# A change to a kernel

A Trainium2 kernel in Tile. Each change is traced through the code before it is run; then its result is given, and at the end why.

## The inputs

From the reference program:

~~~python
D_MODEL = 1024
BATCH = 1
SEQ = 256
DEPTH = 2
CTX_LEN = 256
GRID_W = 64
HEAD_DIM = 64
MIX_W = D_MODEL
A_HEADS = D_MODEL // (4 * HEAD_DIM)
A_DK = HEAD_DIM // 2
A_DV = HEAD_DIM
A_W = A_HEADS * HEAD_DIM
B_HEADS = 3 * D_MODEL // (8 * HEAD_DIM)
B_KV_HEADS = 2
B_W = B_HEADS * HEAD_DIM
B_KV_W = B_KV_HEADS * HEAD_DIM
C_HEADS = 3 * D_MODEL // (8 * HEAD_DIM)
C_W = C_HEADS * HEAD_DIM
WIN_H = 8
WIN_W = 16
Q_BLOCK = 128
ROPE_THETA = 10000.0
EPS = 1e-6
SPLIT_SIZES = (A_W, A_W, A_W, A_W, B_W, B_KV_W, B_KV_W, B_W, C_W, C_W, C_W, C_W)
IN_W = sum(SPLIT_SIZES)
N_MIXERS = 2
RMS_EPS = 1e-6
LN_EPS = 1e-5
GMLP_EXPAND = 2
GMLP_WIDTH = GMLP_EXPAND * D_MODEL
GMLP_CHUNK = 128
GMLP_GROUPS = 8
GMLP_GROUP_WIDTH = GMLP_WIDTH // GMLP_GROUPS
HEADS_PER_GROUP = D_MODEL // HEAD_DIM
DILATED_GROUPS = ((128, 1), (512, 4), (2048, 16))
N_DIL_GROUPS = len(DILATED_GROUPS)
ATTN_WIDTH = HEADS_PER_GROUP * HEAD_DIM
ATTN_BLOCK = 128
N_A_LAYERS = (DEPTH + 1) // 2
def setup_inputs(seed=0):
    out = dict(first_inputs(seed))
    for name, value in second_inputs(seed + 1).items():
        if name != "x":
            out[name + "_2"] = value
    return out
def setup_inputs(seed=0):
    import zlib
    import numpy as np
    out = dict(_drawn_inputs(seed))
    spreads = {}
    factors = {'norm_g': 4.282,
     'b_ada': 4.317,
     'diff_q_norm': 8.0,
     'diff_k_norm': 8.0,
     'lambda_q1': 5.256,
     'lambda_k1': 7.892,
     'lambda_q2': 8.0,
     'lambda_k2': 8.0,
     'diff_subln': 6.096,
     'gqa_q_norm': 8.0,
     'gqa_k_norm': 8.0,
     'nat_q_norm': 8.0,
     'nat_k_norm': 8.0,
     'nat_rpb': 8.0,
     'a_ln_b_2': 30.265,
     'norm_post_2': 4.885,
     'a_ln_g_2': 8.0,
     'a_b_s_2': 4.253}
    for name, (base, spread) in spreads.items():
        noise = np.random.default_rng([zlib.crc32(name.encode()), seed]).standard_normal(out[name].shape)
        drawn = base * np.exp(spread * noise) if base else spread * noise
        out[name] = jnp.asarray(drawn.astype(out[name].dtype))
    for name, factor in factors.items():
        out[name] = (out[name] * factor).astype(out[name].dtype)
    return out
~~~

## The kernel

This version passes the check below. Parts that the changes do not touch are left out, as marked.

~~~python
import math
from contextlib import ExitStack
import numpy as np
import concourse.bass as bass
import concourse.tile as tile
from concourse import mybir
from concourse.masks import make_identity
from concourse._compat import with_exitstack
F32 = mybir.dt.float32
F32R = mybir.dt.float32r
F16 = mybir.dt.float16
BF16 = mybir.dt.bfloat16
AF = mybir.ActivationFunctionType
ALU = mybir.AluOpType
AX = mybir.AxisListType
PSUM = bass.MemoryType.PSUM
P = 128
D = 1024
KC = D // P
EPS = 1e-6
LN_EPS = 1e-5
NEG = -1.0e30
BANKS = {"pj": 3, "sc": 2, "tr": 2}
NW, NRAW, NEARLY = 8, 3, 12
PSCALE = 2.0**14
PLAIN = ("", "", "", "")
HALF = ("", "g", "", "g")
MOST = ("g", "g", "", "g")
KINDS = ("A", "A", "B", "B", "C", "C", "C")
YCOL = (0, 128, 256, 448, 640, 768, 896)
class Line:
    def __init__(self):
        self.t = 0.0
        self.tasks = []
        self.free = {}
    def add(self, gen, delay=0.0, after=()):
        task = {"gen": gen, "at": self.t + delay, "delay": delay, "after": list(after), "done": None}
        self.tasks.append(task)
        return task
    def spend(self, us):
        self.t += us
    def at(self, task):
        if any(d["done"] is None for d in task["after"]):
            return None
        return max([task["at"]] + [d["done"] + task["delay"] for d in task["after"]])
    def step(self, task):
        try:
            d = next(task["gen"])
            task["after"] = []
            task["at"] = self.t + d
        except StopIteration:
            task["done"] = self.t
            self.tasks.remove(task)
    def poll(self):
        while True:
            for task in self.tasks:
                at = self.at(task)
                if at is not None and at <= self.t:
                    break
            else:
                return
            self.step(task)
    def finish(self, *tasks):
        while [x for x in (tasks or self.tasks) if x["done"] is None]:
            at, _, task = min(
                (self.at(x), i, x) for i, x in enumerate(self.tasks) if self.at(x) is not None
            )
            self.t = max(self.t, at)
            self.step(task)
    def take(self, what, n, of):
        held = self.free.setdefault(what, [0.0] * of)
        held.sort()
        if held[n - 1] > self.t:
            return False
        held[:n] = [math.inf] * n
        return True
    def give(self, what, n, later=0.0):
        held = self.free[what]
        for _ in range(n):
            held[held.index(math.inf)] = self.t + later
@with_exitstack
def tile_kernel(ctx, tc, a, out):
    nc = tc.nc
    per = ctx.enter_context(tc.tile_pool(name="per", bufs=1))
    wpool = ctx.enter_context(tc.tile_pool(name="wpool", bufs=1))
    sm = ctx.enter_context(tc.tile_pool(name="sm", bufs=1))
    hpool = ctx.enter_context(tc.tile_pool(name="hpool", bufs=1))
    scr = ctx.enter_context(tc.tile_pool(name="scr", bufs=1))
    psum = ctx.enter_context(tc.tile_pool(name="psum", bufs=1, space=PSUM))
    ident = per.tile([P, P], F32, name="ident")
    make_identity(nc, ident)
    mhalf = per.tile([P, 8], F32, name="mhalf")
    nc.gpsimd.memset(mhalf, -0.5)
    xs = per.tile([P, 2, D], F32, name="xs")
    ccol = per.tile([P, KC, 2], F32, name="ccol")
    gcols = per.tile([P, 2, KC], F32, name="gcols")
    nc.sync.dma_start(ccol, a["ccol"])
    nc.sync.dma_start(gcols, a["gcols"])
    line = Line()
    def urgent(n):
        def deco(f):
            def g(*p, **k):
                with tc.high_priority(n):
                    return f(*p, **k)
            return g
        return deco
    stage = [wpool, NRAW]
    def load_raw(src, q):
        pool, n = stage
        raw = pool.tile([P, 2, 512], F32, tag="raw", bufs=n, name="raw")
        w = src.shape[2]
        nk = 1024 // w
        flat = raw.rearrange("p k c -> p (k c)").rearrange("p (k c) -> p k c", c=w)
        nc.sync.dma_start(flat, src[:, nk * q : nk * q + nk, :])
        return raw
    def load_piece(src, q, how=""):
# ... lines 117 to 119 left out
        raw = load_raw(src, q)
        hi = wpool.tile([P, 2, 512], F32R, tag="whi", bufs=NW, name="whi")
        lo = wpool.tile([P, 2, 512], F32R, tag="wlo", bufs=NW, name="wlo")
# ... lines 123 to 132 left out
    def load_w(src, how=PLAIN):
        return [c for q in range(src.shape[2] // P) for c in load_piece(src, q, how[q])]
    def mm3(ps, act, tb, w, c0, c1, k0=0, first=True, last=True, ks=range(KC)):
        ahi, alo = act
        for k in ks:
            whi, wlo = w[k]
            h = ahi[:, k0 + k, tb * P : (tb + 1) * P]
            l = alo[:, k0 + k, tb * P : (tb + 1) * P]
            st = first and k == 0
            en = last and k == KC - 1
            nc.tensor.matmul(ps, h, whi[:, c0:c1], start=st, stop=False)
            nc.tensor.matmul(ps, l, whi[:, c0:c1], start=False, stop=False)
            nc.tensor.matmul(ps, h, wlo[:, c0:c1], start=False, stop=en)
            line.spend(3 * (0.0135 + max(c1 - c0, 240) / 2400))
            line.poll()
    def rstd_of(ss, n, scale, eps, tag):
        ms = sm.tile([P, 8], F32, tag=tag + "m", bufs=4, name="ms")
        nc.gpsimd.tensor_scalar(ms[:, :n], ss, scale, eps, ALU.mult, ALU.add)
        rs = sm.tile([P, 8], F32, tag=tag + "r", bufs=4, name="rs")
        nc.gpsimd.tensor_tensor(rs[:, :n], ms[:, :n], mhalf[:, :n], ALU.pow)
        return rs[:, :n]
    def s512(name):
        return scr.tile([P, 512], F32, tag="s512", bufs=3, name=name)
    def bank(tag, name, shape=(P, 512)):
        return psum.tile(list(shape), F32, tag=tag, bufs=BANKS[tag], name=name)
    po_bank = psum.tile([P, 2, 2, P], F32, name="po_bank")
    po_next = [0]
    def po_slot():
        po_next[0] ^= 1
        return po_bank[:, po_next[0]]
    def x_act():
        return tuple(hpool.tile([P, KC, 256], F32R, tag=f"hx{t}", name=f"hx{t}") for t in "hl")
    def row_rstd(x, vec=False):
        ss = sm.tile([P, 2], F32, tag="hss", bufs=4, name="hss")
        for hf in range(2):
            junk = scr.tile([P, 512], BF16, tag="sq", bufs=1, name="junk")
            xh = x[:, hf * 512 : (hf + 1) * 512]
            if vec:
                nc.vector.tensor_tensor_reduce(junk, xh, xh, 1.0, 0.0, ALU.mult, ALU.add, ss[:, hf : hf + 1])
            else:
                nc.scalar.activation(junk, xh, AF.Square, accum_out=ss[:, hf : hf + 1])
        sst = sm.tile([P, 1], F32, tag="hst", bufs=4, name="hst")
        nc.vector.tensor_tensor(sst, ss[:, 0:1], ss[:, 1:2], ALU.add)
        return rstd_of(sst, 1, 1.0 / D, EPS, "h")
    def make_h_half(x, rs, hf, t, act, gcol, scol):
        hi, lo = act
        xh = s512("xh")
        nc.vector.tensor_scalar(xh, x[:, hf * 512 : (hf + 1) * 512], rs, None, ALU.mult)
        ps = bank("tr", "hps", (P, 4, P))
        for j in range(4):
            nc.tensor.transpose(ps[:, j, :], xh[:, j * P : (j + 1) * P], ident)
        hf32 = s512("hf32").rearrange("p (c q) -> p c q", c=4)
        for j in range(4):
            k = 4 * hf + j
            g, b = gcol[:, k : k + 1], scol[:, k : k + 1]
            if j >= 2:
                nc.vector.tensor_scalar(hf32[:, j, :], ps[:, j, :], g, b, ALU.mult, ALU.add)
            else:
                nc.scalar.activation(hf32[:, j, :], ps[:, j, :], AF.Identity, scale=g, bias=b)
# ... lines 192 to 209 left out
    def row_halves(t, src):
        nc.sync.dma_start(t, src.partition_broadcast(P))
        return [t[:, hf * 512 : (hf + 1) * 512] for hf in range(2)]
    def y_to_act(c, tb, act, scale):
        hi, lo = act
        n = len(c)
        ps = bank("tr", "yps", (P, 4, P))
        for i, (src, _) in enumerate(c):
            nc.tensor.transpose(ps[:, i, :], src, ident)
        c0 = c[0][1]
        t = slice(tb * P, (tb + 1) * P)
        nc.scalar.mul(hi[:, c0 : c0 + n, t], ps[:, :n, :], scale)
        nc.vector.scalar_tensor_tensor(
            lo[:, c0 : c0 + n, t], ps[:, :n, :], scale, hi[:, c0 : c0 + n, t].bitcast(F32), ALU.mult, ALU.subtract
        )
    def split_v(dst, src, wk, eng=nc.vector):
        w = src.shape[-1]
        of = lambda t: t.rearrange("p (n m d) -> p n m d", m=dst.shape[2], d=64)
        v1, v2, v3 = (dst[:, :, :, i, :] for i in range(3))
        nc.scalar.copy(v1, of(src))
        r1 = of(wk.tile([P, 256], F32, tag="vr", bufs=1, name="vr")[:, :w])
        eng.tensor_tensor(r1, of(src), v1, ALU.subtract)
        nc.gpsimd.tensor_copy(v2, r1)
        nc.gpsimd.tensor_tensor(v3, r1, v2, ALU.subtract)
    @urgent(400)
    def softmax_t(pss, n, nm, sign, z, wk):
        nch = n // P
        pe = wk.tile([P, n], F32, tag="pe", bufs=2, name="pe")
# ... lines 238 to 243 left out
        for zz in zs[1:]:
            nc.gpsimd.tensor_tensor(z, z, zz, ALU.add)
        pp = wk.tile([P, 2, n], F16, tag="pp", bufs=2, name="pp")
        nc.scalar.mul(pp[:, 0, :], pe, PSCALE)
        nc.vector.scalar_tensor_tensor(pp[:, 1, :], pe, PSCALE, pp[:, 0, :], ALU.mult, ALU.subtract)
        pt = wk.tile([P, 2, nch, P], F16, tag="pt", bufs=3, name="pt")
        nc.sync.dma_start_transpose(
            out=pt.rearrange("p a c q -> p (a c) q"), in_=pp.rearrange("p a n -> p (a n)")
        )
        return pt
    @urgent(40)
    def scores(units):
        for i in range(3):
            for o, q, k in units:
                nc.tensor.matmul(o, q[i == 2], k[i == 1], start=(i == 0), stop=(i == 2))
    @urgent(80)
    def pv(ps, pt, vs):
        n = len(vs)
        for i, v in enumerate(vs):
            v = v.rearrange("p t d -> p (t d)")
            nc.tensor.matmul(ps, pt[:, 0, i, :], v[:, 0:128], start=(i == 0), stop=False)
            nc.tensor.matmul(ps[:, 64:128], pt[:, 0, i, :], v[:, 128:192], start=False, stop=False)
            nc.tensor.matmul(ps, pt[:, 1, i, :], v[:, 0:128], start=False, stop=(i == n - 1))
    def small(w, tag, bufs=4):
        return sm.tile([P, w], F32, tag=tag, bufs=bufs, name=tag)
    def first_block():
        with ExitStack() as st:
            pool = lambda name, **k: st.enter_context(tc.tile_pool(name=name, **k))
# ... lines 272 to 274 left out
            x1d = dr.tile([2, P, D], F32, name="x1d")
            def act_tiles(strm):
                if strm == "x":
                    return x_act()
                return tuple(hp.tile([P, KC, 256], F32R, tag=f"h{strm}{t}", name=f"h{strm}{t}") for t in "hl")
            H = {"x": act_tiles("x"), "c": act_tiles("c")}
            yc = [hp.tile([P, D], F32, name=f"yc{tb}") for tb in range(2)]
            ytok = [xs[:, 0, :], xs[:, 1, :], yc[0], yc[1]]
            consts = {}
            bcol = tb_.tile([P, 2, 3, KC], F32, name="bcol")
            nc.sync.dma_start(bcol, a["bcol"])
            nc.gpsimd.tensor_scalar(bcol[:, :, 1, :], bcol[:, :, 1, :], 1.0, None, ALU.add)
            th = tb_.tile([P, KC, 2], F32, name="cth")
            nc.scalar.activation(th, ccol, AF.Tanh, scale=0.5)
            csil = tb_.tile([P, KC, 2], F32, name="csil")
            nc.vector.scalar_tensor_tensor(csil, th, 1.0, ccol, ALU.add, ALU.mult)
            nc.vector.tensor_scalar(csil, csil, 0.5, None, ALU.mult)
            cst = tb_.tile([P, KC, 32], F32, name="cst")
            nc.vector.memset(cst, 0.0)
            nc.vector.tensor_copy(cst[:, :, 0:2], csil)
            sel = tb_.tile([P, 2], F32, name="sel")
            nc.vector.tensor_reduce(
                sel, ident.rearrange("p (a b) -> p b a", a=4)[:, 0:2, :], AX.X, ALU.add
            )
            mcol = [tb_.tile([P, 3, 2, KC], F32, name=f"mcol{l}") for l in range(2)]
            def ada(l, s):
                ps = bank("sc" if l == 0 and s < 4 else "pj", "adaps")
                for q in range(4):
                    raw = load_raw(a["w_ada"][l, s], q)
# ... lines 304 to 315 left out
                nc.vector.tensor_tensor(
                    o, cps, bcol[:, l, s // 2, k].unsqueeze(2).to_broadcast([P, 4, 2]), ALU.add
                )
                if s // 2 == 1:
# ... lines 320 to 322 left out
            def h_halves(l, blks, rstds, hfs):
                for hf in hfs:
                    for blk in blks:
                        act, i = (H["x"], 0) if blk < 2 else (H["c"], 1)
                        make_h_half(
                            ytok[blk], rstds[blk], hf, slice((blk % 2) * P, (blk % 2) * P + P), act,
                            mcol[l][:, 1, i, :], mcol[l][:, 0, i, :],
                        )
            def times_tab(eng, kd, out, x, tab, full=True):
# ... lines 332 to 339 left out
                for i, c0, c1 in ((0, 0, wq), (1, wq, 256)):
                    if i == 1 or full:
                        v = lambda t: t[:, c0:c1].rearrange("p (g d) -> p g d", d=dd)
                        eng.tensor_tensor(
                            v(out), v(x), tab[:, i : i + 1].to_broadcast([P, (c1 - c0) // dd, dd]), ALU.mult
                        )
            def slab_state(l, s, kd):
                vw = 64 if kd == "B" else 128
                qk = [wk.tile([P, 4, 2, P], F32R, tag="qk" + t, bufs=2, name="qk") for t in "hl"]
                qx = None
                if kd == "B":
                    qx2 = wk.tile([P, 2, 4, P], F32R, tag="aux", bufs=1, name="qx")
                    qx = [qx2[:, i] for i in range(2)]
                vt = wk.tile([P, 4, vw // 64, 3, 64], BF16, tag="vt", bufs=2, name="vt")
                bias = None
                if kd == "C":
                    bias = wk.tile([P, 2, 2, 256], F32, tag="aux", bufs=1, name="rpb")
                    for hh in range(2):
                        for tb in range(2):
                            nc.sync.dma_start(bias[:, hh, tb, :], a["rpb"][l, 2 * (s - 4) + hh, tb])
                return qk, qx, vt, bias, {}
            def project(l, s, kd, S, blk, w, tabs, gtab, subt):
                qw = 192 if kd == "B" else 128
                vw = 64 if kd == "B" else 128
                gw = 192 if kd == "B" else 128
                d = 32 if kd == "A" else 64
                qk, qx, vt, bias, gates = S
                strm, tb = ("x", blk) if blk < 2 else ("c", blk - 2)
                full = strm == "x" or l == 0
                act = H[strm]
                ps = bank("pj", "pj")
# ... lines 371 to 373 left out
                pj = wk.tile([P, 512], F32, tag="ev", bufs=4, name="ev")
# ... lines 375 to 377 left out
                sq = scr.tile([P, 256], F32, tag="sq", bufs=1, name="sq")
                nc.scalar.activation(sq[:, c0:256], ps[:, : 256 - c0], AF.Square)
                ss = small(8, "ss")
                nc.vector.tensor_reduce(
                    ss[:, :ng], sq[:, c0:256].rearrange("p (g d) -> p g d", d=d), AX.X, ALU.add
                )
                rs = rstd_of(ss[:, :ng], ng, 1.0 / d, EPS, "q")
                if full:
                    tg = wk.tile([P, 192], F32, tag="tg", bufs=1, name="tg")
                    nc.scalar.activation(tg[:, :gw], pj[:, cg : cg + gw], AF.Tanh, scale=0.5)
                    gt_ = wk.tile([P, 192], F32, tag=f"gate{blk}", bufs=2 if blk < 2 else 1, name="gate")
                    nc.vector.scalar_tensor_tensor(
                        gt_[:, :gw], tg[:, :gw], 1.0, pj[:, cg : cg + gw], ALU.add, ALU.mult
                    )
                    if kd == "A":
                        nc.gpsimd.tensor_tensor(gt_[:, :gw], gt_[:, :gw], subt, ALU.mult)
                    gates[blk] = gt_
                split_v(vt[:, blk : blk + 1], pj[:, 256:cg], wk, nc.gpsimd)
                qn = pj
                qv = pj[:, c0:256].rearrange("p (g d) -> p g d", d=d)
                nc.vector.tensor_tensor(qv, qv, rs.unsqueeze(2).to_broadcast([P, ng, d]), ALU.mult)
                fin = wk.tile([P, 320], F32, tag="fin", bufs=2, name="fin")
                if strm == "x" and kd != "C":
                    t1 = wk.tile([P, 256], F32, tag="t1", bufs=1, name="t1")
                    t2 = wk.tile([P, 256], F32, tag="t2", bufs=1, name="t2")
# ... lines 403 to 425 left out
            def attend(l, s, kd, S, blk, lam):
# ... lines 427 to 439 left out
                for ip, pr in enumerate(prs):
# ... lines 441 to 454 left out
                    for i, (r0, qt, vh) in enumerate(pr):
# ... lines 456 to 464 left out
                        else:
                            nc.vector.tensor_reduce(nm, ps, AX.X, ALU.max, negate=True)
                        pt = softmax_t([ps], nk, nm, 1.0, z[:, i : i + 1], wk)
                        pv(po[:, i, :], pt, [vt[:, kb, vh] for kb in range(kb0, 4)])
                    rz = small(2, "rz", 6)
                    nc.vector.reciprocal(rz[:, :n], z[:, :n])
                    ov = wk.tile([P, 2, 64], F32, tag="ov", bufs=2, name="ov")
                    nc.vector.tensor_reduce(
                        ov[:, :n, :], po[:, :n, :].rearrange("p m (t d) -> p m d t", t=2), AX.X, ALU.add
                    )
                    if kd == "A":
                        lr = small(1, "lr")
                        nc.gpsimd.tensor_tensor(lr, rz[:, 1:2], lam, ALU.mult)
                        nc.vector.tensor_scalar(ov[:, 1, :], ov[:, 1, :], lr, None, ALU.mult)
                        od = wk.tile([P, 64], F32, tag="od", bufs=2, name="od")
                        nc.vector.scalar_tensor_tensor(
                            od, ov[:, 0, :], rz[:, 0:1], ov[:, 1, :], ALU.mult, ALU.subtract
                        )
                        oq = wk.tile([P, 64], F32, tag="oq", bufs=1, name="oq")
# ... lines 484 to 487 left out
                        nc.vector.scalar_tensor_tensor(
                            yt[:, YCOL[s] + 64 * ip : YCOL[s] + 64 * ip + 64], od, ro, gate[:, c],
                            ALU.mult, ALU.mult,
                        )
                    else:
                        for i in range(n):
                            h = 2 * ip + i
                            nc.vector.scalar_tensor_tensor(
                                yt[:, YCOL[s] + 64 * h : YCOL[s] + 64 * h + 64], ov[:, i, :],
                                rz[:, i : i + 1], gate[:, 64 * h : 64 * h + 64], ALU.mult, ALU.mult,
                            )
            def h_all(l, blk):
                rs = {blk: row_rstd(ytok[blk])}
                h_halves(l, (blk,), rs, (0, 1))
            def y_out(ya, blk, cs_):
                yt = ytok[blk]
                y_to_act(
                    [(yt[:, c * P : (c + 1) * P], c) for c in cs_], blk % 2,
                    ya["x" if blk < 2 else "c"], 0.5 / PSCALE,
                )
            gd = [dr.tile([2, KC, P], F32, name=f"gd{l}") for l in range(2)]
            def gates_out(l):
                ps = bank("tr", "gps")
                nc.tensor.transpose(ps[0:16, 0:P], mcol[l][:, 2, :, :].rearrange("p i k -> p (i k)"), ident)
                g = s512("grow")[0:16, 0:P]
                nc.scalar.copy(g, ps[0:16, 0:P])
                nc.sync.dma_start(gd[l].rearrange("i k p -> (i k) p"), g)
            def gates_of(l, i):
                return row_halves(
                    scr.tile([P, D], F32, tag="rowb", bufs=1, name="gtb"), gd[l][i].rearrange("k p -> (k p)")
                )
            def residual(l, blk):
                if l == 0:
                    load_x((blk,))
                else:
                    nc.sync.dma_start(ytok[blk], x1d[blk])
            def out_proj(l, blk, ya, ws, gt):
                strm, tb = ("x", blk) if blk < 2 else ("c", blk - 2)
                for n in range(2):
                    c = slice(n * 512, (n + 1) * 512)
                    ps = bank("pj", "ops")
                    mm3(ps, ya[strm], tb, ws[n], 0, 512)
                    o = ytok[blk][:, c]
                    nc.vector.tensor_tensor(ps, ps, gt[n], ALU.mult)
                    nc.vector.tensor_tensor(o, o, ps, ALU.add)
                    if l == 0 and strm == "x":
                        nc.sync.dma_start(x1d[tb, :, c], o)
            def load_x(blks):
                for blk in blks:
                    src = a["x" if blk < 2 else "ctx"]
                    nc.sync.dma_start(ytok[blk], src[(blk % 2) * P : (blk % 2) * P + P, :])
            with tc.tile_pool(name="stage", bufs=1) as early:
# ... lines 540 to 555 left out
            for nm, w in (("cosA", 32), ("sinA", 32), ("cosB", 64), ("sinB", 64)):
                t = tb_.tile([P, 2, w], F32, name=nm)
                nc.sync.dma_start(t, a[nm])
                consts[nm] = t
            for l in range(2):
                gains = tb_.tile([P, 448], F32, tag="gains", name="gains")
# ... lines 562 to 565 left out
                lp = tb_.tile([P, 2, 32], F32, tag="lp", name="lp")
                nc.vector.tensor_tensor(lp, lamv[:, 0:2, :], lamv[:, 2:4, :], ALU.mult)
                ld = tb_.tile([P, 2], F32, tag="ld", name="ld")
                nc.vector.tensor_reduce(ld, lp, AX.X, ALU.add)
                le = tb_.tile([P, 2], F32, tag="le", name="le")
                nc.scalar.activation(le, ld, AF.Exp)
                lam = tb_.tile([P, 1], F32, tag="lam", name="lam")
                nc.vector.tensor_tensor(lam, le[:, 0:1], le[:, 1:2], ALU.subtract)
                nc.vector.tensor_scalar(lam, lam, float(np.float32(lam_init)), None, ALU.add)
                for c0, c1, f in ((0, 32, 32.0**-0.5), (64, 128, 0.125), (192, 256, 0.125), (320, 448, 1.0 - lam_init)):
                    nc.vector.tensor_scalar(gains[:, c0:c1], gains[:, c0:c1], f, None, ALU.mult)
                gtab = {
                    kd: gains[:, c0:c1].rearrange("p (a d) -> p a d", a=2)
# ... lines 579 to 582 left out
                for kd, n, dd in (("A", 2, 32), ("B", 2, 64)):
                    for cn in ("cos", "sin"):
                        t = tb_.tile([P, 2, n, dd], F32, tag=cn + kd + "t", name=cn + kd + "t")
# ... lines 586 to 594 left out
                for s in range(7):
                    kd = KINDS[s]
                    w = w0 if l == 0 and s == 0 else load_w(a["w_in"][l, s], PLAIN if l else MOST)
                    S = slab_state(l, s, kd)
                    for blk in (2, 3):
                        project(l, s, kd, S, blk, w, tabs, gtab, subt)
                    if l == 0:
# ... lines 602 to 606 left out
                        for blk in (2, 3):
                            attend(l, s, kd, S, blk, lam)
                    elif s == 6:
                        ya["x"] = act_tiles("c")
# ... lines 611 to 620 left out
                    if s < 6:
                        for blk in (0, 1):
                            attend(l, s, kd, S, blk, lam)
                if l == 0:
                    for blk in (2, 3):
# ... lines 626 to 630 left out
                    for blk in (0, 1):
                        attend(l, 6, "C", S, blk, lam)
                    ws = [load_w(a["w_out"][l, n]) for n in range(2)]
                    gt = gates_of(l, 1)
# ... lines 635 to 649 left out
                else:
# ... lines 651 to 656 left out
                    for blk in (0, 1):
                        attend(l, 6, "C", S, blk, lam)
                        y_out(ya, blk, (7,))
                        residual(l, blk)
# ... lines 661 to 663 left out
    def post_add(tb, parts, npost, dst=None):
        ssp = small(4, "pss", 2)
        ts = []
        for i, (ps, c) in enumerate(parts):
            w = ps.shape[-1]
            junk = scr.tile([P, 512], BF16, tag="sq", bufs=1, name="junk")
            nc.scalar.activation(junk[:, :w], ps, AF.Square, accum_out=ssp[:, i : i + 1])
            ts.append(s512("otmp")[:, :w])
            nc.vector.tensor_tensor(ts[i], ps, npost[:, c], ALU.mult)
            if i:
                nc.vector.tensor_tensor(ssp[:, 0:1], ssp[:, 0:1], ssp[:, i : i + 1], ALU.add)
        rs = rstd_of(ssp[:, 0:1], 1, 1.0 / D, EPS, "p")
        for t, (_, c) in zip(ts, parts):
            nc.vector.scalar_tensor_tensor(xs[:, tb, c], t, rs, xs[:, tb, c], ALU.mult, ALU.add)
            if dst is not None:
                nc.sync.dma_start(dst[tb * P : (tb + 1) * P, c], xs[:, tb, c])
    def row(t, src):
        nc.sync.dma_start(t, src.partition_broadcast(P))
        return t
    def gmlp(hx):
        with ExitStack() as st:
            pool = lambda name, **k: st.enter_context(tc.tile_pool(name=name, **k))
            wk = pool("gwk", bufs=1)
            gp = pool("gp", bufs=1)
            lng = gp.tile([P, 2048], F32, name="lng")
            nc.sync.dma_start(lng, a["ln_g"][0].partition_broadcast(P))
            lnb = gp.tile([P, 2048], F32, name="lnb")
            nc.sync.dma_start(lnb, a["ln_b"][0].partition_broadcast(P))
            bs = gp.tile([P, 8], F32, name="bs")
            nc.sync.dma_start(bs, a["b_s"])
            ws = gp.tile([P, 8, P], F32, name="ws")
# ... lines 695 to 700 left out
            vn = [gp.tile([P, 2048], F32, name=f"vn{tb}") for tb in range(2)]
            st6 = [gp.tile([P, 4, 6], F32, name=f"st6_{tb}") for tb in range(2)]
# ... lines 703 to 712 left out
            for tb in range(2):
                mv = sm.tile([P, 2], F32, tag="mv", bufs=2, name="mv")
                nc.vector.bn_aggr(mv, st6[tb])
                rs = rstd_of(mv[:, 1:2], 1, 1.0, LN_EPS, "l")
                for s in range(4):
                    c = slice(s * 512, (s + 1) * 512)
                    nc.vector.tensor_scalar(vn[tb][:, c], vn[tb][:, c], mv[:, 0:1], rs, ALU.subtract, ALU.mult)
                    nc.vector.tensor_tensor(vn[tb][:, c], vn[tb][:, c], lng[:, c], ALU.mult)
                    nc.vector.tensor_tensor(vn[tb][:, c], vn[tb][:, c], lnb[:, c], ALU.add)
            ya = tuple(gp.tile([P, 16, 256], F32R, name=t) for t in ("yh", "yl"))
            for g in range(8):
                w = load_w(a["a_w_in"][4 + g])
                for tb in range(2):
                    pj = bank("pj", "pj")
                    mm3(pj, hx, tb, w, 0, 512)
                    sv = bank("sc", "sv", (P, 256))
                    nc.tensor.matmul(
                        sv, ws[:, g, :], vn[tb][:, g * 256 : (g + 1) * 256], start=True, stop=True
                    )
                    gu = wk.tile([P, 256], F32, tag="gu", bufs=2, name="gu")
                    nc.scalar.activation(gu, pj[:, 0:256], AF.Gelu)
                    tz = wk.tile([P, 256], F32, tag="tz", bufs=2, name="tz")
                    nc.scalar.activation(tz, pj[:, 256:512], AF.Tanh, scale=0.5)
                    nc.vector.scalar_tensor_tensor(gu, sv, bs[:, g : g + 1], gu, ALU.add, ALU.mult)
                    nc.vector.scalar_tensor_tensor(tz, tz, 1.0, pj[:, 256:512], ALU.add, ALU.mult)
                    y = wk.tile([P, 256], F32, tag="gy", bufs=2, name="gy")
                    nc.vector.tensor_tensor(y, gu, tz, ALU.mult)
                    y_to_act([(y[:, i * P : (i + 1) * P], 2 * g + i) for i in range(2)], tb, ya, 0.5)
            npost = row(gp.tile([P, D], F32, name="npost"), a["npost"][0])
            pss = [[bank("sc", "ops")] for tb in range(2)]
            wo = lambda n, kh: load_w(a["a_w_out"][2 * n + kh])
            for kh in range(2):
# ... lines 745 to 748 left out
            for tb in range(2):
                pss[tb].append(bank("pj", "ops"))
                for kh in range(2):
                    mm3(pss[tb][1], ya, tb, w1[kh], 0, 512, k0=8 * kh, first=(kh == 0), last=(kh == 1))
                post_add(tb, [(pss[tb][n], slice(512 * n, 512 * n + 512)) for n in range(2)], npost)
                if tb == 0:
                    h2 = x_act()
                    npre = row_halves(gp.tile([P, D], F32, name="npre"), a["npre"][1])
                make_h_gain(tb, h2, npre)
            return h2
    def dilated(hx):
        with ExitStack() as st:
            pool = lambda name, **k: st.enter_context(tc.tile_pool(name=name, **k))
            wk = pool("dwk", bufs=1)
            dp = pool("dp", bufs=1)
            mask = dp.tile([P, 1152], F32, name="mask")
            nc.sync.dma_start(mask, a["dmask"])
            rope = {}
            for nm in ("cosD", "sinD"):
                rope[nm] = dp.tile([P, 2, 64], F32, name=nm)
                nc.sync.dma_start(rope[nm], a[nm])
            ya = tuple(dp.tile([P, KC, 256], F32R, name=t) for t in ("yh", "yl"))
            def proj(w, tb, n=512):
                pj = bank("pj", "pj")[:, :n]
                mm3(pj, hx, tb, w, 0, n)
                return pj
            def rotate(pj, w, tb):
                t2 = wk.tile([P, 512], F32, tag="t2", bufs=1, name="t2")[:, :w]
                fin = wk.tile([P, 512], F32, tag="fin", bufs=2, name="fin")[:, :w]
                v3 = lambda t: t.rearrange("p (g d) -> p g d", d=64)
                hv = lambda t, j: t.rearrange("p (g two h) -> p g two h", two=2, h=32)[:, :, j, :]
                tab = lambda nm: rope[nm][:, tb, :].unsqueeze(1).to_broadcast([P, w // 64, 64])
                for j in range(2):
                    st_ = rope["sinD"][:, tb, 32 * (1 - j) : 32 * (2 - j)].unsqueeze(1).to_broadcast([P, w // 64, 32])
                    nc.vector.tensor_tensor(hv(t2, j), hv(pj[:, :w], 1 - j), st_, ALU.mult)
                nc.vector.tensor_tensor(v3(fin), v3(pj[:, :w]), tab("cosD"), ALU.mult)
                nc.vector.tensor_tensor(fin, fin, t2, ALU.add)
                return fin
            def rotate_pe(fin, n, tb, qk, g0):
                tp = bank("tr", "tp", (P, 4, P))
                for i in range(n):
                    nc.tensor.transpose(tp[:, i, :], fin[:, i * P : (i + 1) * P], ident)
                line.spend(0.11 * n)
                hi, lo = (t[:, 2 * g0 : 2 * g0 + n, tb * P : (tb + 1) * P] for t in qk)
                nc.scalar.copy(hi, tp[:, :n, :])
                nc.vector.tensor_tensor(lo, tp[:, :n, :], hi.bitcast(F32), ALU.subtract)
                yield 1.6
            def attend(pr, tb, qk, v01, v2, gate):
                nkb = tb + 1
                nk = nkb * P
                madd = mask[:, 0:384] if tb == 0 else mask[:, 384:1152]
                cuts = (((0, 2), (1,)), ((0,), (2, 1)))
                order = (0, 2, 1)
                z = small(2, "z", 6)
                yq = wk.tile([P, P], F32, tag="yq", bufs=2, name="yq")
                tiles = {}
                def head_scores(hh, banks, at):
                    us = {}
                    for ic, gs in enumerate(cuts[hh]):
                        sc_ = banks[ic][:, at[ic] : at[ic] + len(gs) * nk]
                        tiles[hh, ic] = sc_
                        for j, g in enumerate(gs):
                            c, r0 = (4, 64 * hh) if g == 2 else (2 * hh, 64 * g)
                            us[g] = (
                                sc_[:, j * nk : (j + 1) * nk],
                                [t[r0 : r0 + 64, c, tb * P : (tb + 1) * P] for t in qk],
                                [t[r0 : r0 + 64, c + 1, 0:nk] for t in qk],
                            )
                    return us
                pts = {}
                def soft(hh):
                    nm = 3.0e38
                    c = 0
                    for ic, gs in enumerate(cuts[hh]):
                        ps, m = tiles[hh, ic], small(1, "nm")
                        w = len(gs) * nk
                        nc.vector.tensor_tensor_reduce(
                            ps, ps, madd[:, c : c + w], -0.125, nm, ALU.add, ALU.min, m
                        )
                        nm = m
                        c += w
                    pts[hh] = softmax_t(
                        [tiles[hh, ic] for ic in range(2)], 3 * nk, nm, -1.0, z[:, hh : hh + 1], wk
                    )
                if tb == 0:
                    while not line.take("sc", 2, 2):
                        yield 0.3
                    banks = [bank("sc", "sc") for _ in range(2)]
                    us = [head_scores(hh, banks, (256 * hh, P * hh)) for hh in range(2)]
                    for hh in range(2):
                        scores([us[hh][0], us[hh][1]])
                    scores([us[0][2], us[1][2]])
                    line.spend(1.0)
                    for hh in range(2):
                        soft(hh)
                    line.give("sc", 2, 3.5)
                    yield 6.0
                else:
                    for hh in range(2):
                        while not line.take("sc", 2, 2):
                            yield 0.3
                        us = head_scores(hh, [bank("sc", "sc") for _ in range(2)], (0, 0))
                        scores([us[0], us[1]])
                        scores([us[2]])
                        line.spend(1.0)
                        soft(hh)
                        line.give("sc", 2, 3.5)
                        if hh == 0:
                            yield 3.0
                    yield 3.0
                while not line.take("po", 1, 1):
                    yield 0.3
                po = po_slot()
                vs = lambda hh: [
                    (v01[:, g, kb, hh] if g < 2 else v2[:, kb, hh]) for g in order for kb in range(nkb)
                ]
                pv(po[:, 0, :], pts[0], vs(0))
                line.spend(0.45 * nkb)
                yield 1.5 if tb == 0 else 3.0
                pv(po[:, 1, :], pts[1], vs(1))
                line.spend(0.45 * nkb)
                line.give("po", 1, 1.2)
                rz = small(2, "rz", 6)
                nc.vector.reciprocal(rz, z)
                ov = wk.tile([P, 2, 64], F32, tag="ov", bufs=2, name="ov")
                nc.vector.tensor_reduce(ov, po.rearrange("p m (t d) -> p m d t", t=2), AX.X, ALU.add)
                for hh in range(2):
                    c = slice(64 * hh, 64 * hh + 64)
                    nc.vector.scalar_tensor_tensor(
                        yq[:, c], ov[:, hh, :], rz[:, hh : hh + 1], gate[:, c], ALU.mult, ALU.mult
                    )
                yield 3.0
                y_to_act([(yq, pr)], tb, ya, 0.5 / PSCALE)
                line.spend(0.11)
                yield 1.5
            ys = [None, None]
            def pair(pr, last):
                qk = [wk.tile([P, 6, 256], F32R, tag="qk" + t, bufs=2, name="qk") for t in "hl"]
                v01 = wk.tile([P, 2, 2, 2, 3, 64], BF16, tag="v01", bufs=2, name="v01")
                v2 = wk.tile([P, 2, 2, 3, 64], BF16, tag="v2", bufs=2, name="v2")
                turned, gates = {}, {}
                def qkv(i, tb):
                    pj = proj(ws[i], tb)
                    fin = rotate(pj, 512 if i == 0 else 256, tb)
                    if i == 1:
                        split_v(v01[:, :, tb], pj[:, 256:512], wk)
                    turned[i, tb] = line.add(rotate_pe(fin, 4 - 2 * i, tb, qk, 2 * i), 3.5)
                def vz(tb):
                    pj = proj(ws[2], tb, 256)
                    split_v(v2[:, tb : tb + 1], pj[:, :P], wk)
                    tg = wk.tile([P, P], F32, tag="tg", bufs=1, name="tg")
                    nc.scalar.activation(tg, pj[:, P:], AF.Tanh, scale=0.5)
                    gates[tb] = wk.tile([P, P], F32, tag=f"gate{tb}", bufs=2, name="gate")
                    nc.vector.scalar_tensor_tensor(gates[tb], tg, 1.0, pj[:, P:], ALU.add, ALU.mult)
                    after = [turned[i, b] for i in range(2) for b in range(tb + 1)] + [y for y in ys if y]
                    ys[tb] = line.add(attend(pr, tb, qk, v01, v2, gates[tb]), 0.0, [x for x in after if x["done"] is None])
                ws = {}
                for i in range(2):
                    ws[i] = load_w(a["b_w_qk"][pr, i], HALF)
                    qkv(i, 0)
                    qkv(i, 1)
                ws[2] = load_w(a["b_w_vz"][pr], HALF)
                vz(0)
                vz(1)
            for pr in range(8):
                pair(pr, pr == 7)
            npost = row(dp.tile([P, D], F32, name="npost"), a["npost"][1])
            ws = [load_w(a["b_w_out"][n]) for n in range(2)]
            part = {}
            for tb, n in ((0, 0), (0, 1), (1, 0)):
                part[tb, n] = bank("pj", "ops")
                mm3(part[tb, n], ya, tb, ws[n], 0, 512, ks=range(7))
            line.finish(ys[0])
            for n in range(2):
                mm3(part[0, n], ya, 0, ws[n], 0, 512, ks=(7,))
            post_add(0, [(part[0, n], slice(512 * n, 512 * n + 512)) for n in range(2)], npost, out)
            line.finish()
            mm3(part[1, 0], ya, 1, ws[0], 0, 512, ks=(7,))
            parts = [(part[1, 0], slice(0, 512))]
            for c0 in (512, 768):
                ps = bank("sc", "ops")[:, :256]
                mm3(ps, ya, 1, ws[1], c0 - 512, c0 - 256)
                parts.append((ps, slice(c0, c0 + 256)))
            post_add(1, parts, npost, out)
    hx = gmlp(first_block())
    with tc.manual_schedule(engines={mybir.EngineType.PE}):
        dilated(hx)
def _slabs(w, c=512):
    k, n = w.shape
    return np.ascontiguousarray(w.reshape(k // P, P, n // c, c).transpose(2, 1, 0, 3))
def _first_columns():
    r = lambda o, n: list(range(o, o + n))
    cols = []
    for i in range(2):
        for o in (0, 256, 512, 768):
            cols += r(o + 128 * i, 128)
    for i in range(2):
        cols += r(1024 + 192 * i, 192) + r(1408 + 64 * i, 64) + r(1536 + 64 * i, 64) + r(1664 + 192 * i, 192)
    for i in range(3):
        for o in (2048, 2432, 2816, 3200):
            cols += r(o + 128 * i, 128)
    return np.array(cols)
def _axial(d):
    nf = d // 4
    inv = np.float32(10000.0) ** (-np.arange(nf, dtype=np.float32) / np.float32(nf))
    t = np.arange(256)
    row = (t // 64).astype(np.float32)
    col = (t % 64).astype(np.float32)
    ang = np.concatenate([row[:, None] * inv, col[:, None] * inv], axis=-1).astype(np.float32)
    return np.cos(ang), np.sin(ang)
def _tables(cos, sin, scale=1.0):
    f = lambda m: np.ascontiguousarray(m.reshape(2, P, -1).transpose(1, 0, 2).astype(np.float32))
    return f(np.concatenate([cos, cos], -1)), f(np.concatenate([sin, -sin], -1))
def _layout(inp):
    g = lambda n: np.asarray(inp[n])
    f32 = np.float32
    A = {}
# ... lines 966 to 976 left out
    for l in range(2):
        dq, dk, bq, bk = (g(n)[l] for n in ("diff_q_norm", "diff_k_norm", "gqa_q_norm", "gqa_k_norm"))
        nq, nk, sl = (g(n)[l] for n in ("nat_q_norm", "nat_k_norm", "diff_subln"))
        gains.append(
            np.concatenate([dq, dk, bq, bk, nq, nk, np.tile(sl, 2)])
# ... lines 982 to 987 left out
    r, c = t // 64, t % 64
    dr = r[None, :] - r[:, None] + 7
    dc = np.clip(c[None, :] - c[:, None] + 15, 0, 30)
    c0 = np.clip(c - 8, 0, 48)
    win = (c[None, :] >= c0[:, None]) & (c[None, :] < c0[:, None] + 16)
    rpb = g("nat_rpb")[:, :, dr, dc]
    A["rpb"] = np.ascontiguousarray(np.where(win, rpb, f32(NEG)).reshape(2, 6, 2, P, 256).astype(f32))
    A["cosA"], A["sinA"] = _tables(*_axial(32))
    A["cosB"], A["sinB"] = _tables(*_axial(64))
    cols = list(range(2048, 4096))
    for i in range(8):
        cols += list(range(256 * i, 256 * i + 256)) + list(range(4096 + 256 * i, 4096 + 256 * i + 256))
    A["a_w_in"] = _slabs(g("a_w_in_2")[0][:, np.array(cols)])
    wo = g("a_w_out_2")[0]
# ... lines 1002 to 1007 left out
    A["npost"] = np.ascontiguousarray(g("norm_post_2"))
    qk, vz = [], []
    for p in range(8):
        blk = lambda i, j: list(range(3072 * i + 1024 * j + 128 * p, 3072 * i + 1024 * j + 128 * p + 128))
        for hh in (slice(0, 64), slice(64, 128)):
            qk += blk(0, 0)[hh] + blk(1, 0)[hh] + blk(0, 1)[hh] + blk(1, 1)[hh]
        qk += blk(2, 0) + blk(2, 1) + blk(0, 2) + blk(1, 2)
        vz += blk(2, 2) + blk(3, 0)
    w = g("b_w_in_2")[0]
    A["b_w_qk"] = _slabs(w[:, np.array(qk)]).reshape(8, 2, P, KC, 512)
    A["b_w_vz"] = _slabs(w[:, np.array(vz)], 256)
    A["b_w_out"] = _slabs(g("b_w_out_2")[0])
    inv = f32(1.0) / (f32(10000.0) ** (np.arange(0, 64, 2, dtype=f32) / f32(64)))
    ang = np.arange(256, dtype=f32)[:, None] * inv[None, :]
    A["cosD"], A["sinD"] = _tables(np.cos(ang), np.sin(ang))
    rel = t[:, None] - t[None, :]
    ms = []
    for win_, dil in ((128, 1), (512, 4), (2048, 16)):
        ok = (rel >= 0) & (rel <= win_) & (rel % dil == 0)
        ms.append(np.where(ok, f32(0), f32(NEG)))
    m0 = np.concatenate([ms[g][:P, :P] for g in (0, 2, 1)], 1)
    m1 = np.concatenate([ms[g][P:, :] for g in (0, 2, 1)], 1)
    A["dmask"] = np.ascontiguousarray(np.concatenate([m0, m1], 1).astype(f32))
    return A
def kernel(**inputs):
    import concourse.bacc as bacc
    from concourse.bass_utils import run_bass_kernel_spmd
    nc = bacc.Bacc("TRN2", target_bir_lowering=False, num_devices=1)
    A = _layout(inputs)
    arrays, aps = {}, {}
    for name, arr in A.items():
        arr = np.ascontiguousarray(arr)
        arrays[f"in_{name}"] = arr
        aps[name] = nc.dram_tensor(f"in_{name}", arr.shape, mybir.dt.from_np(arr.dtype), kind="ExternalInput").ap()
    out = nc.dram_tensor("out_x", (256, D), F32, kind="ExternalOutput").ap()
# ... lines 1043 to 1047 left out
~~~

## The check

Each version is built for the chip and then run in the instruction-level simulator with its race detector on. The run must end, and the outputs must be finite and agree with the reference within bounds. A version can fail by a data race, a semaphore race, a deadlock, NaN or inf, wrong values, a read of memory that it has not written, or a refusal by the build. The simulator fills memory that was never written with NaN and refuses most reads of bytes that still belong to an earlier tile. Tile gives a tile its slot at its first write; tiles of one tag take their slots in the order in which the code first writes them, while other ready work may be reordered; a deadlock over slots is found when the kernel is built.

## Change 1, to the kernel above

~~~diff
--- before.py
+++ after.py
@@ -841,8 +841,8 @@
                     line.spend(1.0)
                     for hh in range(2):
                         soft(hh)
-                    line.give("sc", 2, 3.5)
-                    yield 6.0
+                    line.give("sc", 2, 6.2)
+                    yield 12.5
                 else:
                     for hh in range(2):
                         while not line.take("sc", 2, 2):
@@ -852,10 +852,10 @@
                         scores([us[2]])
                         line.spend(1.0)
                         soft(hh)
-                        line.give("sc", 2, 3.5)
+                        line.give("sc", 2, 5.0)
                         if hh == 0:
-                            yield 3.0
-                    yield 3.0
+                            yield 5.0
+                    yield 7.0
                 while not line.take("po", 1, 1):
                     yield 0.3
                 po = po_slot()
@@ -864,7 +864,7 @@
                 ]
                 pv(po[:, 0, :], pts[0], vs(0))
                 line.spend(0.45 * nkb)
-                yield 1.5 if tb == 0 else 3.0
+                yield 0.6 if tb == 0 else 5.0
                 pv(po[:, 1, :], pts[1], vs(1))
                 line.spend(0.45 * nkb)
                 line.give("po", 1, 1.2)
@@ -877,7 +877,7 @@
                     nc.vector.scalar_tensor_tensor(
                         yq[:, c], ov[:, hh, :], rz[:, hh : hh + 1], gate[:, c], ALU.mult, ALU.mult
                     )
-                yield 3.0
+                yield 5.0
                 y_to_act([(yq, pr)], tb, ya, 0.5 / PSCALE)
                 line.spend(0.11)
                 yield 1.5
@@ -892,7 +892,7 @@
                     fin = rotate(pj, 512 if i == 0 else 256, tb)
                     if i == 1:
                         split_v(v01[:, :, tb], pj[:, 256:512], wk)
-                    turned[i, tb] = line.add(rotate_pe(fin, 4 - 2 * i, tb, qk, 2 * i), 3.5)
+                    turned[i, tb] = line.add(rotate_pe(fin, 4 - 2 * i, tb, qk, 2 * i), 5.0)
                 def vz(tb):
                     pj = proj(ws[2], tb, 256)
                     split_v(v2[:, tb : tb + 1], pj[:, :P], wk)
~~~

### Trace

1. The hunks, in order.
- Hunk 1, `attend`, tb == 0: the "sc" banks are given back 6.2 after instead of 3.5, and the generator sleeps 12.5 instead of 6.0.
- Hunk 2, tb == 1: give 5.0 instead of 3.5, sleep 5.0 between heads instead of 3.0, and 7.0 after the heads instead of 3.0.
- Hunk 3: sleep between the two `pv` calls is 0.6 (tb 0) or 5.0 (tb 1), was 1.5 or 3.0.
- Hunk 4: sleep before `y_to_act` is 5.0, was 3.0.
- Hunk 5: `rotate_pe` starts 5.0 after `rotate`, was 3.5.

No shape, tag or operand changes. The emission order of `dilated` on TensorE changes, and it is fixed by `tc.manual_schedule(engines={mybir.EngineType.PE})`. Among the tags touched by order are "sc", "tr", "fin", "qkh/qkl", "v01", "v2", "gate" and "yq".

2. Clock of the projections. `line.spend(3 * (0.0135 + max(c1 - c0, 240) / 2400))` gives 0.68 per k and 5.44 per 512-wide `proj`. It gives 0.36 per k and 2.88 per 256-wide one. A pair has four wide and two narrow ones: 27.5. Its four `rotate_pe` calls spend 0.44+0.44+0.22+0.22 = 1.3. One pair of attends spends 2.0 + 3.9 = 5.9. So a pair takes about 34.8 when the attends keep up.

3. Hunk 5: can a third "fin" (bufs=2) be written before the first is transposed? After `fin` of (0,0), the next proj reaches +5.44 at k=7, which is ≥ 5.0. Its transposes are therefore emitted before the next `rotate`. The same holds for (0,1) and (1,0). For (1,1) the two narrow projections give 5.77, so it is emitted near k=5 of `vz(1)`. At most one fin is pending; this closes by count.

4. Hunks 1 and 2, the "sc" banks. Tb 0 gives at +6.2 and sleeps 12.5, so the next `take` succeeds. Tb 1 gives at +5.0 and sleeps 5.0; `held[n - 1] > self.t` is false at equality. No endless `yield 0.3` arises. "po" is given at +1.2 and the next take is much later, so it too succeeds.

5. Are attends serial? In `vz`, `after` holds `[y for y in ys if y]`, both latest attends, so each attend starts only when the previous ones are done. Sleeps of one task start after its own spends. Old sleeps: tb 0 6+1.5+3+1.5 = 12; tb 1 3+3+3+3+1.5 = 13.5. With 5.9 of spends that is 31.4, less than 34.8 before the granularity of `poll` is added, so attends about kept up. New sleeps: 12.5+0.6+5+1.5 = 19.6, and 5+7+5+5+1.5 = 23.5. With spends the total is 49.0, and about 51 with the granularity of `poll`. That exceeds 34.8.

6. Question: does anything hold `pair` back when attends lag? The loop `for pr in range(8): pair(pr, pr == 7)` has no `line.finish`. `qkv` and `vz` never wait for an old `ys`. `rotate_pe` is added without `after`. The only finishes stand after all pairs. So nothing holds it back.

7. Timeline, approximate.
- Pair 0: `vz(0)` ends at 25.8; attend starts at 26.1; `vz(1)` ends near 30. Attend tb 0 ends near 48.5, and tb 1 near 77.5. Its last scores fall near 55 and its last `pv` near 70.
- Pair 1: projections 30 to 62. Attends 77.5 to 129, last scores near 106, last pv near 121.
- Pair 2: projections 62 to 96.5. It reuses pair 0's slots. First qk write is near 73 (after 55); v01 near 79 (after 70). Both close.
- Pair 3: projections 96.5 to 131. First qk write is near 108, against 106. v01 is written near 114 by `nc.scalar.copy(v1, of(src))`, while pair 1's last `pv` is emitted near 121. That is a delay, perhaps survivable with three "pj" banks.
- Pair 4: projections from 131. Its first `rotate_pe` falls near 143. Pair 2's attend starts at 129, and its last scores are near 129+22.4+6.2 = 157.6.

8. Pair 4 in slots. `qk = [wk.tile([P, 6, 256], F32R, tag="qk" + t, bufs=2, ...)` means pair 4 needs pair 2's slot. `nc.scalar.copy(hi, tp[:, :n, :])` is its first write, so it waits for all readers of pair 2's qk, the last being scores near 157.6 in TensorE order. Until that copy runs, its `tp` bank stays occupied. "tr" has 2 banks. The transposes of (0,0) take one near 143, and those of (0,1) the other near 149. The next "tr" user is `y_to_act` of pair 2 tb 0 near 150, or the rotate of (1,0) near 154. Either needs a bank whose reader is blocked. TensorE's fixed order puts it before the scores near 157.6. The Trainium skill has matmuls start and complete in program order, so those scores cannot pass it.

The cycle is: "tr" transpose → copy out of tp → qk slot of pair 2 → scores of pair 2 → the same TensorE queue.

9. Is the margin only a few units? The lag grows by about 16 per pair. Pair 5's first rotate falls near 177, while pair 3's attends begin only near 180. Its six "tr" users and its v01 writes would all precede every reader of pair 3. Estimation error of several units cannot remove that. Pair 6 and pair 7 are worse.

10. Could a race or stale read come first? Semaphores and slots are still generated from the accesses, and each value is still written in code before it is read: `after` contains `turned` for every block the attend reads. Per-tile accumulation stays whole. Two "pj" accumulations interleaved with scores use other banks. No space changed.

11. Left-out lines of `load_piece` and `softmax_t` are not visible; the verdict rests on `mm3`, `Line`, `pair`, `rotate_pe` and `attend`, whose deciding lines are printed.

12. Weighing: fin and the sc bookkeeping hold. The lengthened sleeps make the attends slower than the projections, and the double-buffered qk, v01, v2 and gate tiles are then requested ahead of their old readers in a fixed TensorE order. The forecast is a slot deadlock, certain on every schedule and found at the build, around pair 4 or 5.

Verdict before the run: it deadlocks (chance of passing: 5 in 100).

### Result

The version deadlocked.

~~~text
DeadlockException: Deadlock detected!
Tile qk_11589 (needed by I-11734, InstTensorCopy from kernel.py::793) is waiting for a slot of tag 'qkh' of pool 'dwk' (bufs=2); all of that tag's slots are held by qk_10781, qk_11196.
Tile v01_11591 (needed by I-11830, InstTensorCopy from kernel.py::229) is waiting for a slot of tag 'v01' (without tag= or offset=, a tile's tag is its name) of pool 'dwk' (bufs=2); all of that tag's slots are held by v01_10783, v01_11198.
Tile yps_11854 (needed by I-11855, InstMatmult from kernel.py::218) is waiting for a slot of tag 'tr' of pool 'psum' (bufs=2); all of that tag's slots are held by tp_11729, tp_11814.
Tile raw_12323 (needed by I-12324, InstDMACopy from kernel.py::114) is waiting for a slot of tag 'raw' (without tag= or offset=, a tile's tag is its name) of pool 'wpool' (bufs=3); all of that tag's slots are held by raw_12165, raw_12172, raw_12178.
Tile whi_12167 (needed by I-12169, InstTensorCopy from kernel.py::126) is waiting for a slot of tag 'whi' (without tag= or offset=, a tile's tag is its name) of pool 'wpool' (bufs=8); all of that tag's slots are held by whi_11763, whi_11909, whi_11915, whi_12024, whi_12030, whi_12037, whi_12043, whi_12161.
If the tiles on a line above must be live at the same time, raise bufs= for their tag or give some of them another tag.
  line 1043, in kernel: with tile.TileContext(nc, schedule_with_timeline_sim=True) as tc:
~~~

## Trying a fix

Step 8 found this: `qk_11589`, tag 'qkh', waits at the copy on line 793 while 'tr' is full with `tp_11729` and `tp_11814`, starving `yps_11854`. The repair here bounds how far `pair` runs ahead, which step 6 found unbounded.

~~~diff
--- before.py
+++ after.py
@@ -908,4 +908,6 @@
                     qkv(i, 0)
                     qkv(i, 1)
+                if pr:
+                    line.finish(*ys)
                 ws[2] = load_w(a["b_w_vz"][pr], HALF)
                 vz(0)
~~~

Before `vz`, `ys` names the previous pair's attends, so pair pr - 2 is wholly emitted before its qk, v01, v2 or gate slots return. Pair 6 is also finished before `ks=range(7)` reads its chunk of `ya`, which a lag alone would leave unwritten. At most two "fin" tiles stay pending, since 5.44 and 5.77 exceed 5.0. `finish` always finds a runnable task. The remaining risk lies in left-out lines. Chance of passing: 90 in 100.

The patched version passed the check.

The pass confirms that the added wait lets the build order the program; the patched version was not run on a chip. It cures the fault and keeps every longer sleep, but it adds more order than the slots need. They need at most the pair two back finished, and this wait drains the previous pair before `vz`. That gives up overlap of its attends with the later projections. No run tested alone whether `ks=range(7)` needed it.

## Why change 1 failed

A slot is taken at the first write and freed after its tile's last use, so in a fixed TensorE order, when all of the tag's slots are held, the TensorE readers of a tile that holds one must stand ahead of any TensorE work that waits on that write. The taking at the first write comes from the check's text; the message shows the slots held and the writes that wait; the fixed order comes from `tc.manual_schedule`. Before the change no wait in `pair` enforced it. Only the shorter sleeps did, since a pair's two attends (about 31.4 of sleeps and spends, and more with the granularity of `poll`) took about as long on `Line`'s clock as a whole trip of `pair` (about 34.8), which counts the attends' own spends besides the projections and the turns.

On a chip. The build stops while the instructions are being ordered, so no program exists and nothing reaches a chip.

The trace in hindsight. Step 8 decided it, after the rates of step 5 and the missing wait of step 6.

Step 9 is false where it says "Its six "tr" users and its v01 writes would all precede every reader of pair 3". Pair 5's two `y_to_act` calls follow its own attends. By the trace's own times pair 3's attends begin near 180, so only the first turn, near 177, precedes them, and the second falls near 183. What holds is that the turns precede pair 3's last scores, near 209.

Step 10 is false where it says "each value is still written in code before it is read". Its reason covers only what an attend reads. Nothing waits for pair 6 before the `mm3` calls with `ks=range(7)`, and at the rates of step 5 the projections of all pairs end long before pair 6's `y_to_act` calls write its chunk of `ya`. The build reported the slots, so the result does not show this second fault.

The result leaves "fin" and "sc" out of its list of waits. It prints no pair index, so "around pair 4 or 5" stays open. The patched version's pass bears out step 6: one wait inside `pair` is enough, with all the longer sleeps kept.

To carry over. When delays change in a hand-timed TensorE order, add up the producer's and the consumer's time per trip, and count in the producer's trip what the consumer spends on the same clock. If the consumer is slower, look for a wait that keeps the old readers of a reused slot ahead of the TensorE work that waits on the slot's next write, and the writes of a shared tile ahead of its reads in the code.
